# A change to a kernel

A Trainium2 kernel in Tile. Each change is traced through the code before it is run; then its result is given, and at the end why.

## The inputs

From the reference program:

~~~python
D_MODEL = 1024
BATCH = 1
SEQ = 512
DEPTH = 1
FOURIER_GROUPS = 4
FOURIER_WIDTH = D_MODEL // 2
FOURIER_GROUP_DIM = FOURIER_WIDTH // FOURIER_GROUPS
MLA_HEADS = 8
QK_NOPE_DIM = 64
QK_ROPE_DIM = 32
V_HEAD_DIM = (D_MODEL // 2) // MLA_HEADS
Q_LORA_RANK = 384
KV_LORA_RANK = 256
Q_BLOCK = 128
ROPE_THETA = 10000.0
D_FF = 2816
NORM_EPS = 1e-6
N_ADA = 9
W_IN_COLS = FOURIER_WIDTH + Q_LORA_RANK + KV_LORA_RANK + QK_ROPE_DIM + 2 * D_MODEL
SPLIT_1 = FOURIER_WIDTH
SPLIT_2 = SPLIT_1 + Q_LORA_RANK
SPLIT_3 = SPLIT_2 + KV_LORA_RANK
SPLIT_4 = SPLIT_3 + QK_ROPE_DIM
kernel_name = "hybrid_fourier_mla_macaron_adaln_encoder"
_drawn_inputs = setup_inputs
def setup_inputs(seed: int = 0) -> dict:
    key = jax.random.key(seed)
    ks = jax.random.split(key, 24)
    f32 = jnp.float32
    def w(k, shape, fan_in, gain=1.0):
        return (jax.random.normal(k, shape, f32) * (gain * fan_in ** -0.5)).astype(f32)
    def gain(k, shape):
        return 1.0 + 0.02 * jax.random.normal(k, shape, f32)
    L, D = DEPTH, D_MODEL
    x = jax.random.normal(ks[0], (BATCH, SEQ, D), f32)
    c = jax.random.normal(ks[1], (BATCH, D), f32)
    offs = jax.random.randint(ks[2], (BATCH, 1), 0, 1024, dtype=jnp.int32)
    positions = (offs + jnp.arange(SEQ, dtype=jnp.int32)[None, :]).astype(jnp.int32)
    return {
        "x": x,
        "c": c,
        "positions": positions,
        "ada_w": w(ks[3], (L, D, N_ADA * D), D, 0.2),
        "ada_b": 0.02 * jax.random.normal(ks[4], (L, N_ADA * D), f32),
        "ffn1_norm": gain(ks[5], (L, D)),
        "ffn1_w_gate": w(ks[6], (L, D, D_FF), D),
        "ffn1_w_up": w(ks[7], (L, D, D_FF), D),
        "ffn1_w_down": w(ks[8], (L, D_FF, D), D_FF),
        "mix_norm": gain(ks[9], (L, D)),
        "w_in": w(ks[10], (L, D, W_IN_COLS), D),
        "q_norm": gain(ks[11], (L, Q_LORA_RANK)),
        "w_q_up": w(ks[12], (L, Q_LORA_RANK, MLA_HEADS * (QK_NOPE_DIM + QK_ROPE_DIM)), Q_LORA_RANK),
        "kv_norm": gain(ks[13], (L, KV_LORA_RANK)),
        "w_kv_up": w(ks[14], (L, KV_LORA_RANK, MLA_HEADS * (QK_NOPE_DIM + V_HEAD_DIM)), KV_LORA_RANK),
        "w_fourier_out": w(ks[15], (L, FOURIER_WIDTH, D), FOURIER_WIDTH),
        "w_mla_out": w(ks[16], (L, MLA_HEADS * V_HEAD_DIM, D), MLA_HEADS * V_HEAD_DIM),
        "w_out": w(ks[17], (L, D, D), D),
        "ffn2_norm": gain(ks[18], (L, D)),
        "ffn2_w_gate": w(ks[19], (L, D, D_FF), D),
        "ffn2_w_up": w(ks[20], (L, D, D_FF), D),
        "ffn2_w_down": w(ks[21], (L, D_FF, D), D_FF),
        "final_norm": gain(ks[22], (D,)),
    }
def setup_inputs(seed=0):
    import zlib
    import numpy as np
    out = dict(_drawn_inputs(seed))
    spreads = {}
    factors = {'ada_b': 4.585,
     'ffn1_norm': 8.0,
     'mix_norm': 8.0,
     'q_norm': 8.0,
     'w_q_up': 8.0,
     'kv_norm': 8.0,
     'w_kv_up': 5.728,
     'w_mla_out': 5.274,
     'ffn2_norm': 64.0,
     'final_norm': 8.194}
    for name, (base, spread) in spreads.items():
        noise = np.random.default_rng([zlib.crc32(name.encode()), seed]).standard_normal(out[name].shape)
        drawn = base * np.exp(spread * noise) if base else spread * noise
        out[name] = __import__('jax').numpy.asarray(drawn.astype(out[name].dtype))
    for name, factor in factors.items():
        out[name] = (out[name] * factor).astype(out[name].dtype)
    return out
~~~

## The kernel

This version passes the check below.

~~~python
from contextlib import ExitStack
import numpy as np
import concourse.bass as bass
import concourse.tile as tile
from concourse import mybir
from concourse.masks import make_identity
from concourse._compat import with_exitstack
F32 = mybir.dt.float32
F32R = mybir.dt.float32r
I32 = mybir.dt.int32
AF = mybir.ActivationFunctionType
ALU = mybir.AluOpType
AX = mybir.AxisListType
PSUM = bass.MemoryType.PSUM
P = 128
D = 1024
S = 512
HALF = S // 2
DFF = 2816
NF = DFF // P
NC = D // P
NADA = 9
HEADS = 8
NOPE, ROPE, VD = 64, 32, 64
QR, KVR = 384, 256
FW = 512
NG = FW // P
EPS = 1e-6
SM_SCALE = float((NOPE + ROPE) ** -0.5)
PARTS = (6, 6, 6, 4)
SLOT = 1024
NSLOT = 28
NRAW = 5
NSPLIT = 6
LEAD = 3
SH1, SC1, G1, SH2, SC2, G2, SH3, SC3, G3 = range(9)
def _two_pi_parts():
    two_pi = 6.283185307179586476925286766559
    c1 = 6.28125
    c2 = float(np.float32(np.floor((two_pi - c1) * 2.0**20) / 2.0**20))
    c3 = float(np.float32(two_pi - c1 - c2 + 2.4492935982947064e-16))
    d = float(np.remainder(np.longdouble(2.0**13), np.longdouble("6.28318530717958647692528676655900577")))
    e = float(np.remainder(np.longdouble(2.0**22), np.longdouble("6.28318530717958647692528676655900577")))
    d = d - two_pi if d > np.pi else d
    e = e - two_pi if e > np.pi else e
    d1, e1 = np.round(d * 1024) / 1024, np.round(e * 1024) / 1024
    return (c1, c2, c3), (d1, d - d1), (e1, e - e1)
@with_exitstack
def encoder_layer(ctx: ExitStack, tc: tile.TileContext, a: dict):
    nc = tc.nc
    const = ctx.enter_context(tc.tile_pool(name="const", bufs=1))
    wpool = ctx.enter_context(tc.tile_pool(name="wpool", bufs=NRAW))
    flex = ctx.enter_context(tc.tile_pool(name="flex", bufs=NSLOT))
    tmp = ctx.enter_context(tc.tile_pool(name="tmp", bufs=2))
    ps = ctx.enter_context(tc.tile_pool(name="ps", bufs=4, space=PSUM))
    count = [0]
    def nm(base):
        count[0] += 1
        return f"{base}_{count[0]}"
    def pbank(tag="mm", bufs=6):
        return ps.tile([P, S], F32, tag=tag, name=nm("ps_" + tag), bufs=bufs)
    def slot():
        return flex.tile([P, 2, S], F32R, tag="f", name=nm("f"))
    def slot32():
        return flex.tile([P, 2, S], F32, tag="f", name=nm("g"))
    def fetch(src, n):
        raw = wpool.tile([P, SLOT], F32, tag="raw", name=nm("raw"))
        nc.sync.dma_start(raw[:, :n], src)
        return raw
    def split(raw, n, engine=nc.vector):
        hi = wpool.tile([P, SLOT], F32R, tag="hi", name=nm("hi"), bufs=NSPLIT)
        lo = wpool.tile([P, SLOT], F32R, tag="lo", name=nm("lo"), bufs=NSPLIT)
        nc.scalar.copy(hi[:, :n], raw[:, :n])
        engine.tensor_sub(lo[:, :n], raw[:, :n], hi[:, :n].bitcast(F32))
        return hi, lo
    def unit(src, n, engine=nc.vector):
        return split(fetch(src, n), n, engine)
    def mm3(out, lh, ll, rh, rl, first, last):
        nc.tensor.matmul(out, lhsT=lh, rhs=rh, start=first, stop=False)
        nc.tensor.matmul(out, lhsT=lh, rhs=rl, start=False, stop=False)
        nc.tensor.matmul(out, lhsT=ll, rhs=rh, start=False, stop=last)
    def split_to(hi, lo, src):
        nc.scalar.copy(hi, src)
        nc.vector.tensor_sub(lo, src, hi.bitcast(F32))
    ident = const.tile([P, P], F32, name="ident")
    ones = const.tile([P, P], F32, name="ones")
    nc.gpsimd.memset(ones, 1.0)
    first_table = const.tile([P, 1], F32, name="first_table")
    crow = slot32()[0:1]
    nc.sync.dma_start(crow, a["c"].rearrange("o (h t) -> o h t", h=2))
    x = [slot32() for _ in range(NC // 2)]
    def xs(c, lo=0, hi=S):
        return x[c // 2][:, c % 2, lo:hi]
    for i in range(NC // 2):
        nc.sync.dma_start(x[i], a["xT"][2 * i * P:2 * (i + 1) * P, :].rearrange("(c p) t -> p c t", p=P))
    make_identity(nc, ident)
    nhalf = const.tile([P, 2], F32, name="nhalf")
    nc.gpsimd.memset(nhalf, -0.5)
    cb = slot32()
    sq1 = [slot32() for _ in range(NC // 2)]
    acc1 = sq1[0][:, 0]
    mod = const.tile([P, 72], F32, name="mod")
    def ada_dot(j):
        raw = fetch(a["ada_w"][j], D)
        nc.vector.scalar_tensor_tensor(raw, raw, 1.0, cb.rearrange("p c t -> p (c t)"), op0=ALU.mult, op1=ALU.mult,
                                       accum_out=mod[:, j:j + 1])
    def inv_rms(sq, n, width, tag=("aux", 2)):
        R = pbank("aux", 2)
        los = range(0, width, HALF)
        tots, rs, dgs = [], [], []
        for lo in los:
            tot = pbank(*tag)
            for t in range(2):
                nc.tensor.matmul(tot[:, t:t + 1], lhsT=sq[:, lo + t * P:lo + (t + 1) * P], rhs=ones[:, 0:1],
                                 start=True, stop=True)
            tots.append(tot)
        for tot in tots:
            ms = tmp.tile([P, 2], F32, tag="ms", name=nm("ms"))
            nc.vector.tensor_scalar(ms, tot[:, :2], 1.0 / n, EPS, op0=ALU.mult, op1=ALU.add)
            r = tmp.tile([P, 2], F32, tag="r", name=nm("r"))
            nc.gpsimd.tensor_tensor(r, ms, nhalf, op=ALU.pow)
            rs.append(r)
        for r in rs:
            dg = tmp.tile([P, HALF], F32, tag="dg", name=nm("dg"))
            for t in range(2):
                nc.vector.tensor_scalar_mul(dg[:, t * P:(t + 1) * P], ident, r[:, t:t + 1])
            dgs.append(dg)
        for lo, dg in zip(los, dgs):
            nc.tensor.matmul(R[:, lo:lo + HALF], lhsT=ones, rhs=dg, start=True, stop=True)
        return R[:, :width]
    with tc.manual_schedule(engines={mybir.EngineType.DVE, mybir.EngineType.Activation}):
        nc.scalar.activation(first_table, ones[:, 0:1], AF.Silu)
        for i in range(NC // 2):
            for c in range(2):
                nc.scalar.activation(sq1[i][:, c], xs(2 * i + c), AF.Square)
            nc.vector.tensor_add(sq1[i][:, 0], sq1[i][:, 0], sq1[i][:, 1])
            if i:
                nc.vector.tensor_add(acc1, acc1, sq1[i][:, 0])
            if i < 2:
                p = pbank()
                nc.tensor.matmul(p, lhsT=ones[0:1, :], rhs=crow[:, i], start=True, stop=True)
                nc.scalar.activation(cb[:, i], p, AF.Silu)
        ada_dot(SC1 * NC)
        small = const.tile([P, a["small"].shape[1]], F32, name="small")
        nc.sync.dma_start(small, a["small"])
        R1 = inv_rms(acc1, D, S, ("mm", 6))
        ada_dot(SH1 * NC)
    o = 0
    cols = {}
    for name, n in (("ada_b", 72), ("n1", 8), ("nm", 8), ("n2", 8), ("nf", 8), ("qn", 3), ("kvn", 2),
                    ("freq", 1), ("phase", 1), ("sgn", 1)):
        cols[name] = small[:, o:o + n]
        o += n
    def ada_bias(j):
        nc.vector.tensor_add(mod[:, j:j + 1], mod[:, j:j + 1], cols["ada_b"][:, j:j + 1])
    def ada(j):
        ada_dot(j)
        ada_bias(j)
    def mod_of(block, c=None):
        return mod[:, block * NC:(block + 1) * NC] if c is None else mod[:, block * NC + c:block * NC + c + 1]
    G = {k: const.tile([P, NC], F32, name="G" + k) for k in ("1", "2", "3")}
    gate = {k: const.tile([P, NC], F32, name="gate" + k) for k in ("1", "3")}
    def make_G(key, norm, sc, c):
        nc.vector.scalar_tensor_tensor(G[key][:, c:c + 1], mod_of(sc, c), 1.0, cols[norm][:, c:c + 1],
                                       op0=ALU.add, op1=ALU.mult)
    class SumSq:
        def __init__(self, width):
            self.acc = tmp.tile([P, S], F32, tag="ssum", name=nm("ssum"))
            self.width, self.n = width, 0
        def add(self, src):
            w = self.width
            if self.n == 0:
                nc.scalar.activation(self.acc[:, :w], src, AF.Square)
            else:
                sq = tmp.tile([P, S], F32, tag="sq", name=nm("sq"))
                nc.scalar.activation(sq[:, :w], src, AF.Square)
                nc.vector.tensor_add(self.acc[:, :w], self.acc[:, :w], sq[:, :w])
            self.n += 1
    def scaled(c, lo, hi, R, key):
        t = tmp.tile([P, S], F32, tag="t", name=nm("t"))
        nc.vector.scalar_tensor_tensor(t[:, :hi - lo], xs(c, lo, hi), G[key][:, c:c + 1], R,
                                       op0=ALU.mult, op1=ALU.mult)
        return t[:, :hi - lo]
    def shifted(h, c, lo, hi, t, sh):
        nc.scalar.activation(h[c][:, 0, lo:hi], t, AF.Identity, bias=mod_of(sh, c))
        nc.vector.scalar_tensor_tensor(h[c][:, 1, lo:hi], t, mod_of(sh, c), h[c][:, 0, lo:hi].bitcast(F32),
                                       op0=ALU.add, op1=ALU.subtract)
    def make_h(h, lo, hi, ssq, key, sh):
        R = inv_rms(ssq.acc, D, hi - lo)
        for c in range(NC):
            shifted(h, c, lo, hi, scaled(c, lo, hi, R, key), sh)
    halves = ((0, HALF), (HALF, S))
    def ffn(h, wg, wu, wd, gk, lead, background, after):
        def hidden(pg, pu):
            sg = tmp.tile([P, S], F32, tag="sg", name=nm("sg"))
            nc.scalar.activation(sg, pg, AF.Silu)
            nc.vector.tensor_mul(sg, pu, sg)
            s = slot()
            split_to(s[:, 0], s[:, 1], sg)
            return s
        def products(f, w, out, lo, hi):
            for c in range(NC):
                cs = slice(c * P, (c + 1) * P)
                mm3(out[:, lo:hi], w[0][:, cs], w[1][:, cs], h[c][:, 0, lo:hi], h[c][:, 1, lo:hi],
                    c == 0, c == NC - 1)
        f0 = 0
        for pi, nk in enumerate(PARTS):
            act = []
            f = f0
            if pi == 0 and lead is not None:
                act += [hidden(*p) for p in lead()]
                f += LEAD
            elif pi == 0:
                w = [unit(t[i], D) for i in range(2) for t in (wg, wu)]
                out = [pbank() for _ in w]
                for lo, hi in halves:
                    for i in range(4):
                        products(f + i // 2, w[i], out[i], lo, hi)
                for i in range(2):
                    act.append(hidden(*out[2 * i:2 * i + 2]))
                f += 2
            for f in range(f, f0 + nk):
                g, u = unit(wg[f], D), unit(wu[f], D)
                pg, pu = pbank(), pbank()
                products(f, g, pg, 0, S)
                products(f, u, pu, 0, S)
                act.append(hidden(pg, pu))
                background()
            last = pi == len(PARTS) - 1
            if not last:
                for m in range(NC):
                    dh, dl = unit(wd[m, :, f0:f0 + nk, :], nk * P)
                    out = pbank()
                    for k in range(nk):
                        ks = slice(k * P, (k + 1) * P)
                        mm3(out, dh[:, ks], dl[:, ks], act[k][:, 0], act[k][:, 1], k == 0, k == nk - 1)
                    nc.vector.scalar_tensor_tensor(xs(m), out, gate[gk][:, m:m + 1], xs(m),
                                                   op0=ALU.mult, op1=ALU.add)
            else:
                units = []
                for m in range(0, NC, 2):
                    raw = wpool.tile([P, SLOT], F32, tag="raw", name=nm("raw"))
                    for j in range(2):
                        nc.sync.dma_start(raw[:, j * nk * P:(j + 1) * nk * P], wd[m + j, :, f0:f0 + nk, :])
                    units.append(split(raw, 2 * nk * P))
                for lo, hi in halves:
                    ssq = SumSq(hi - lo)
                    for m in range(NC):
                        dh, dl = units[m // 2]
                        out = pbank()
                        for k in range(nk):
                            ks = slice(((m % 2) * nk + k) * P, ((m % 2) * nk + k + 1) * P)
                            mm3(out[:, :hi - lo], dh[:, ks], dl[:, ks], act[k][:, 0, lo:hi], act[k][:, 1, lo:hi],
                                k == 0, k == nk - 1)
                        nc.vector.scalar_tensor_tensor(xs(m, lo, hi), out[:, :hi - lo], gate[gk][:, m:m + 1],
                                                       xs(m, lo, hi), op0=ALU.mult, op1=ALU.add)
                        ssq.add(xs(m, lo, hi))
                    after(lo, hi, ssq)
            f0 += nk
    h1 = [slot() for _ in range(NC)]
    def lead():
        out = [pbank() for _ in range(2 * LEAD)]
        for c in range(NC):
            if c:
                ada_dot(SC1 * NC + c)
                ada_dot(SH1 * NC + c)
            ada_bias(SC1 * NC + c)
            ada_bias(SH1 * NC + c)
            make_G("1", "n1", SC1, c)
            raw = fetch(a["lead"][c], 2 * LEAD * P)
            shifted(h1, c, 0, S, scaled(c, 0, S, R1, "1"), SH1)
            wh, wl = split(raw, 2 * LEAD * P, engine=nc.gpsimd)
            for w, part in ((wh, 0), (wh, 1), (wl, 0)):
                for i in range(2 * LEAD):
                    nc.tensor.matmul(out[i], lhsT=w[:, i * P:(i + 1) * P], rhs=h1[c][:, part],
                                     start=c == 0 and w is wh and part == 0, stop=c == NC - 1 and w is wl)
        return [out[2 * i:2 * i + 2] for i in range(LEAD)]
    half_pair = slot32()
    tq = [half_pair[:, 0], half_pair[:, 1]]
    table = slot32()[:, 0]
    smat = const.tile([64, P], F32, name="smat")
    def rope_tables():
        (c1, c2, c3), (d1, d2), (e1, e2) = _two_pi_parts()
        M0, M13, M22 = 1.5 * 2.0**23, 1.5 * 2.0**36, 1.5 * 2.0**45
        V = nc.vector
        ang, s1, s2 = slot32(), slot32(), slot32()
        A, B, C, E, F, H = ang[:, 0], ang[:, 1], s1[:, 0], s1[:, 1], s2[:, 0], s2[:, 1]
        nc.gpsimd.dma_start(smat, a["smat"])
        pos = tmp.tile([P, S], I32, tag="sg", name="pos")
        nc.gpsimd.dma_start(pos, a["positions"].broadcast_to([P, S]))
        yield
        V.tensor_copy(A, pos)
        V.tensor_scalar_mul(A, A, cols["freq"])
        V.tensor_scalar(B, A, M13, M13, op0=ALU.add, op1=ALU.subtract)
        yield
        V.tensor_sub(A, A, B)
        V.tensor_scalar(C, B, M22, M22, op0=ALU.add, op1=ALU.subtract)
        V.tensor_sub(B, B, C)
        yield
        V.tensor_scalar_mul(E, B, d2 * 2.0**-13)
        V.scalar_tensor_tensor(F, B, d1 * 2.0**-13, A, op0=ALU.mult, op1=ALU.add)
        V.scalar_tensor_tensor(A, C, e1 * 2.0**-22, F, op0=ALU.mult, op1=ALU.add)
        yield
        V.scalar_tensor_tensor(B, C, e2 * 2.0**-22, E, op0=ALU.mult, op1=ALU.add)
        V.tensor_scalar(C, A, float(1.0 / (2 * np.pi)), M0, op0=ALU.mult, op1=ALU.add)
        V.tensor_scalar(E, C, M0, None, op0=ALU.subtract)
        yield
        V.scalar_tensor_tensor(F, E, -c1, A, op0=ALU.mult, op1=ALU.add)
        V.scalar_tensor_tensor(A, E, -c2, F, op0=ALU.mult, op1=ALU.add)
        V.scalar_tensor_tensor(F, E, -c3, A, op0=ALU.mult, op1=ALU.add)
        yield
        V.tensor_add(A, F, B)
        V.tensor_scalar(C, A, cols["phase"], None, op0=ALU.add)
        V.tensor_scalar(E, C, float(np.pi), float(-2 * np.pi), op0=ALU.is_gt, op1=ALU.mult)
        yield
        V.tensor_add(F, C, E)
        V.tensor_scalar(H, F, 3.1415925, -3.1415925, op0=ALU.min, op1=ALU.max)
        nc.scalar.activation(table, H, AF.Sin, scale=cols["sgn"])
        yield
        nc.gpsimd.memset(tq[0][0:64], SM_SCALE)
        nc.gpsimd.memset(tq[1][64:128], SM_SCALE)
        V.tensor_scalar_mul(tq[0][64:128], table[64:128], SM_SCALE)
        V.tensor_scalar_mul(tq[1][0:64], table[0:64], SM_SCALE)
        yield
    def later_ada():
        for b, c in [(G1, c) for c in range(NC)] + [(b, c) for c in range(NC) for b in (SC2, SH2)] + \
                [(b, c) for b in (G2, SC3, SH3, G3) for c in range(NC)]:
            ada(b * NC + c)
            if b in (SC2, SC3):
                make_G("2" if b == SC2 else "3", "nm" if b == SC2 else "n2", b, c)
            if b in (G1, G3):
                k = "1" if b == G1 else "3"
                nc.vector.tensor_scalar_mul(gate[k][:, c:c + 1], mod_of(b, c), 0.5)
            yield
    ada_steps, rope_steps = later_ada(), rope_tables()
    calls = [0]
    def background():
        calls[0] += 1
        for _ in range(3 if calls[0] <= 3 else 2):
            next(ada_steps, None)
        if calls[0] >= 6:
            next(rope_steps, None)
    h2 = [slot() for _ in range(NC)]
    ffn(h1, a["wg1"], a["wu1"], a["wd1"], "1", lead, background,
        lambda lo, hi, ssq: make_h(h2, lo, hi, ssq, "2", SH2))
    xd = a["xd"]
    for i in range(NC // 2):
        nc.gpsimd.dma_start(xd[i], x[i])
    def in_weights(i):
        return unit(a["win"][i], D)
    def in_products(w, out, lo, hi):
        for c in range(NC):
            cs = slice(c * P, (c + 1) * P)
            mm3(out[:, lo:hi], w[0][:, cs], w[1][:, cs], h2[c][:, 0, lo:hi], h2[c][:, 1, lo:hi], c == 0, c == NC - 1)
    def in_chunk(i):
        w, out = in_weights(i), pbank()
        in_products(w, out, 0, S)
        return out
    I_KV, I_Q, I_U, I_GA, I_GB = 1, 3, 6, 10, 18
    w4 = [in_weights(i) for i in range(4)]
    o4 = [pbank() for _ in w4]
    for lo, hi in halves:
        for w, out in zip(w4, o4):
            in_products(w, out, lo, hi)
    K = [slot() for _ in range(2)]
    kt = tmp.tile([P, S], F32, tag="sg", name="kt")
    nc.vector.tensor_mul(kt[0:64], o4[0][0:64], table[0:64])
    lat = []
    kv_sq, q_sq = SumSq(S), SumSq(S)
    def keep(p, sq):
        t = slot32()
        nc.scalar.copy(t[:, 0], p)
        sq.add(t[:, 0])
        lat.append(t)
    keep(o4[1], kv_sq)
    keep(o4[2], kv_sq)
    keep(o4[3], q_sq)
    keep(in_chunk(I_Q + 1), q_sq)
    def latent(ts, sq, rank, norm):
        R = inv_rms(sq.acc, rank, S)
        for i, t in enumerate(ts):
            nc.vector.scalar_tensor_tensor(t[:, 1], t[:, 0], cols[norm][:, i:i + 1], R, op0=ALU.mult, op1=ALU.mult)
            s = slot()
            split_to(s[:, 0], s[:, 1], t[:, 1])
            yield s
    pkr = pbank()
    nc.tensor.matmul(pkr, lhsT=smat, rhs=kt[0:64], start=True, stop=True)
    split_to(K[0][64:128, 0], K[0][64:128, 1], pkr[64:128])
    split_to(K[1][0:64, 0], K[1][0:64, 1], pkr[0:64])
    kvl = list(latent(lat[:2], kv_sq, KVR, "kvn"))
    keep(in_chunk(I_Q + 2), q_sq)
    uf = []
    def fourier_in(g):
        p = in_chunk(I_U + g)
        t = tmp.tile([P, S], F32, tag="sg", name=nm("u"))
        nc.scalar.copy(t, p)
        eo = tmp.tile([P, S], F32, tag="sg", name=nm("eo"))
        nc.vector.tensor_add(eo[:, :HALF], t[:, :HALF], t[:, HALF:])
        nc.vector.tensor_sub(eo[:, HALF:], t[:, :HALF], t[:, HALF:])
        s = slot()
        split_to(s[:, 0], s[:, 1], eo)
        uf.append(s)
        next(ada_steps, None)
    fourier_in(0)
    ql = list(latent(lat[2:], q_sq, QR, "qn"))
    for g in range(1, NG):
        fourier_in(g)
    ga = [slot32() for _ in range(NC // 2)]
    gb = [slot32() for _ in range(NC // 2)]
    def gate_chunk(m):
        p = in_chunk(I_GA + m)
        nc.scalar.activation((ga if m < NC else gb)[m % NC // 2][:, m % 2], p, AF.Sigmoid)
        next(ada_steps, None)
    gate_chunk(0)
    csh, csl = unit(a["cs"], 2 * P)
    td = [unit(a["td"][s], SLOT) for s in range(2)]
    yf = []
    for g in range(NG):
        po = pbank()
        abs_ = []
        for s in range(2):
            p = pbank()
            for j in range(2):
                rs = slice(s * HALF + j * P, s * HALF + (j + 1) * P)
                mm3(p[:, j * HALF:(j + 1) * HALF], uf[g][:, 0, rs], uf[g][:, 1, rs], csh[:, :HALF], csl[:, :HALF],
                    True, True)
            ab = slot()
            split_to(ab[:, 0], ab[:, 1], p)
            abs_.append(ab)
        gate_chunk(1 + g)
        for s in range(2):
            n = 0
            for j in range(2):
                for part in range(2):
                    rs = slice(j * HALF + part * P, j * HALF + (part + 1) * P)
                    ts_ = slice(n * HALF, (n + 1) * HALF)
                    mm3(po[:, s * HALF:(s + 1) * HALF], abs_[s][:, 0, rs], abs_[s][:, 1, rs],
                        td[s][0][:, ts_], td[s][1][:, ts_], n == 0, n == 3)
                    n += 1
        y = slot()
        yv = y.rearrange("p h (m s) -> p h s m", s=2)
        pv = po.rearrange("p (s m) -> p s m", s=2)
        nc.scalar.copy(yv[:, 0], pv)
        nc.vector.tensor_sub(yv[:, 1], pv, yv[:, 0].bitcast(F32))
        yf.append(y)
    for m in range(1 + NG, 2 * NC):
        gate_chunk(m)
    for _ in ada_steps:
        pass
    v = []
    def make_values(hv):
        vw = unit(a["wv"][hv], S)
        v.append([slot() for _ in range(2)])
        for j2 in range(2):
            p = pbank()
            for j in range(2):
                js = slice((2 * j2 + j) * P, (2 * j2 + j + 1) * P)
                for k in range(2):
                    ks = slice(k * HALF, (k + 1) * HALF)
                    mm3(p[:, j * HALF:(j + 1) * HALF], kvl[k][:, 0, js], kvl[k][:, 1, js], vw[0][:, ks], vw[1][:, ks],
                        k == 0, k == 1)
            t = v[hv][j2].rearrange("p j (r d) -> p (j r) d", d=4 * VD)
            p = p.rearrange("p (r d) -> p r d", d=2 * VD)
            for src, hi, lo in ((p[:, :, :VD], t[:, :, :VD], t[:, :, VD:2 * VD]),
                                (p[:, :, VD:], t[:, :, 3 * VD:], t[:, :, 2 * VD:3 * VD])):
                split_to(hi, lo, src)
    def values(hd, j):
        cs = slice(j % 2 * S + hd % 4 * P, j % 2 * S + (hd % 4 + 1) * P)
        return v[hd // 4][j // 2].rearrange("p j n -> p (j n)")[:, cs]
    def keys(pair):
        w = unit(a["wk"][pair], 2 * P, nc.gpsimd)
        p = pbank()
        for k in range(2):
            ks = slice(k * P, (k + 1) * P)
            mm3(p, w[0][:, ks], w[1][:, ks], kvl[k][:, 0], kvl[k][:, 1], k == 0, k == 1)
        split_to(K[0][0:64, 0], K[0][0:64, 1], p[0:64])
        return p
    def odd_keys(p):
        split_to(K[1][64:128, 0], K[1][64:128, 1], p[64:128])
    def queries(hd):
        par = hd % 2
        w = unit(a["wq"][hd], 3 * P, nc.gpsimd)
        p = pbank()
        for k in range(3):
            ks = slice(k * P, (k + 1) * P)
            mm3(p, w[0][:, ks], w[1][:, ks], ql[k][:, 0], ql[k][:, 1], k == 0, k == 2)
        qt = tmp.tile([P, S], F32, tag="sg", name=nm("qt"))
        nc.vector.tensor_mul(qt, p, tq[par])
        q = slot()
        split_to(q[:, 0], q[:, 1], qt)
        return q
    class Head:
        def __init__(self, hd, q):
            self.hd, self.q = hd, q
            self.st = tmp.tile([P, 12], F32, tag="st", name=nm("st"), bufs=3)
            pr = [slot32() for _ in range(2)]
            self.pr = [pr[c // 2][:, c % 2] for c in range(4)]
            self.pts = []
        def scores(self, c):
            kh, kl = K[self.hd % 2][:, 0], K[self.hd % 2][:, 1]
            st, pr, js = self.st, self.pr[c], slice(c * P, (c + 1) * P)
            sc = pbank()
            mm3(sc, self.q[:, 0, js], self.q[:, 1, js], kh, kl, True, True)
            nc.vector.tensor_reduce(st[:, c:c + 1], sc, axis=AX.X, op=ALU.max, negate=True)
            nc.scalar.activation(pr, sc, AF.Exp, bias=st[:, c:c + 1], accum_out=st[:, 4 + c:5 + c])
            nc.vector.reciprocal(st[:, 8 + c:9 + c], st[:, 4 + c:5 + c])
            nc.gpsimd.tensor_scalar(pr, pr, st[:, 8 + c:9 + c], 1.0, op0=ALU.mult, op1=ALU.mult)
        def turned(self, j):
            if j == 0:
                self.po = pbank()
            pp = pbank("aux", 2)
            for c in range(4):
                nc.tensor.transpose(pp[:, c * P:(c + 1) * P], self.pr[c][:, j * P:(j + 1) * P], ident)
            s = slot()
            split_to(s[:, 0], s[:, 1], pp)
            self.pts.append(s)
        def product(self, j):
            w = values(self.hd, j)
            for part in range(2):
                nc.tensor.matmul(self.po, lhsT=w, rhs=self.pts[j][:, part], start=j == 0 and part == 0,
                                 stop=j == 3 and part == 1)
        def out(self):
            par, pair = self.hd % 2, self.hd // 2
            if par == 0:
                oat.append(slot())
            rows, other = slice(par * 64, par * 64 + 64), slice(64 - par * 64, 128 - par * 64)
            t = tmp.tile([P, S], F32, tag="t", name=nm("o"))
            nc.scalar.copy(t[rows], self.po[other])
            nc.vector.tensor_add(t[rows], self.po[rows], t[rows])
            split_to(oat[pair][rows, 0], oat[pair][rows, 1], t[rows])
    oat = []
    def fourier_out(m):
        wh, wl = unit(a["wfo"][m], NG * P)
        out = pbank()
        for k in range(NG):
            ks = slice(k * P, (k + 1) * P)
            mm3(out, wh[:, ks], wl[:, ks], yf[k][:, 0], yf[k][:, 1], k == 0, k == NG - 1)
        nc.vector.tensor_mul(ga[m // 2][:, m % 2], out, ga[m // 2][:, m % 2])
    def ya(m):
        return ga[m // 2][:, m % 2]
    for m in range(4):
        fourier_out(m)
    make_values(0)
    odd_keys(keys(0))
    first = Head(0, queries(0))
    fourier_out(4)
    fourier_out(5)
    for c in range(4):
        first.scores(c)
    q_next = [queries(1)]
    fourier_out(6)
    fourier_out(7)
    def attention():
        head = first
        for hd in range(HEADS):
            after = Head(hd + 1, q_next[0]) if hd + 1 < HEADS else None
            for j in range(4):
                if after:
                    after.scores(j)
                head.turned(j)
                if j:
                    head.product(j - 1)
                if j == 0 and hd + 2 < HEADS:
                    q_next[0] = queries(hd + 2)
                if j == 2 and hd == 2:
                    make_values(1)
                if j == 1 and hd + 2 < HEADS and hd % 2 == 0:
                    kp = keys(hd // 2 + 1)
            if hd + 2 < HEADS and hd % 2 == 0:
                odd_keys(kp)
            head.product(3)
            head.out()
            head = after
    attention()
    x2 = [slot32() for _ in range(NC // 2)]
    x[:] = x2
    for i in range(NC // 2):
        nc.gpsimd.dma_start(x[i], xd[i])
    ym = []
    for m in range(NC):
        wh, wl = unit(a["wmo"][m], 4 * P)
        out = pbank()
        for k in range(4):
            ks = slice(k * P, (k + 1) * P)
            mm3(out, wh[:, ks], wl[:, ks], oat[k][:, 0], oat[k][:, 1], k == 0, k == 3)
        t = tmp.tile([P, S], F32, tag="sg", name=nm("yb"))
        nc.vector.tensor_mul(t, out, gb[m // 2][:, m % 2])
        nc.gpsimd.tensor_add(t, t, ya(m))
        s = slot()
        split_to(s[:, 0], s[:, 1], t)
        ym.append(s)
    for m in range(NC):
        wh, wl = unit(a["wout"][m, :, 0:4, :], 4 * P)
        out = pbank()
        for k in range(4):
            ks = slice(k * P, (k + 1) * P)
            mm3(out, wh[:, ks], wl[:, ks], ym[k][:, 0], ym[k][:, 1], k == 0, k == 3)
        nc.vector.scalar_tensor_tensor(xs(m), out, mod_of(G2, m), xs(m), op0=ALU.mult, op1=ALU.add)
    units = []
    for m in range(0, NC, 2):
        raw = wpool.tile([P, SLOT], F32, tag="raw", name=nm("raw"))
        for j in range(2):
            nc.sync.dma_start(raw[:, j * 4 * P:(j + 1) * 4 * P], a["wout"][m + j, :, 4:8, :])
        units.append(split(raw, SLOT))
    h3 = [slot() for _ in range(NC)]
    for lo, hi in halves:
        ssq = SumSq(hi - lo)
        for m in range(NC):
            wh, wl = units[m // 2]
            out = pbank()
            for k in range(4):
                ks = slice(((m % 2) * 4 + k) * P, ((m % 2) * 4 + k + 1) * P)
                mm3(out[:, :hi - lo], wh[:, ks], wl[:, ks], ym[4 + k][:, 0, lo:hi], ym[4 + k][:, 1, lo:hi],
                    k == 0, k == 3)
            nc.vector.scalar_tensor_tensor(xs(m, lo, hi), out[:, :hi - lo], mod_of(G2, m), xs(m, lo, hi),
                                           op0=ALU.mult, op1=ALU.add)
            ssq.add(xs(m, lo, hi))
        make_h(h3, lo, hi, ssq, "3", SH3)
    def final(lo, hi, ssq):
        R = inv_rms(ssq.acc, D, hi - lo)
        for m in range(NC):
            nc.vector.scalar_tensor_tensor(xs(m, lo, hi), xs(m, lo, hi), cols["nf"][:, m:m + 1], R,
                                           op0=ALU.mult, op1=ALU.mult)
            if m % 2:
                nc.sync.dma_start(a["out"][lo // HALF, m // 2], x[m // 2][:, :, lo:hi])
    ffn(h3, a["wg2"], a["wu2"], a["wd2"], "3", None, lambda: None, final)
def _units(w, cols=None):
    w = w if cols is None else w[:, cols]
    k, m = w.shape
    return np.ascontiguousarray(w.reshape(k // P, P, m // P, P).transpose(2, 1, 0, 3))
def _chunks(v):
    return np.ascontiguousarray(v.reshape(-1, P).T)
def _constants():
    f32 = np.float32
    row = np.arange(P) % 64
    i = (np.arange(P) % 16).astype(f32)
    freq = (f32(1) / np.power(10000.0, (i * f32(2) / f32(ROPE)).astype(np.float64)).astype(f32)).astype(f32)
    phase = np.where(row < 32, f32(np.pi / 2), f32(0)).astype(f32)
    sgn = np.where((row >= 32) & (row < 48), f32(-1), f32(1)).astype(f32)
    smat = (np.arange(64)[:, None] % 32 == np.arange(P)[None, :] % 32).astype(f32)
    n = np.arange(P)
    ang = 2 * np.pi * ((n[:, None] * n[None, :]) % P) / P
    cs = np.concatenate([np.cos(ang), np.sin(ang)], axis=1).astype(f32)
    td = np.zeros((2, P, 4, HALF))
    for s in range(2):
        for j in range(2):
            t = j * P + np.arange(P)[:, None]
            k = 2 * np.arange(HALF)[None, :] + s
            ang = 2 * np.pi * ((t * k) % S) / S
            td[s, :, 2 * j] = np.cos(ang) / 256
            td[s, :, 2 * j + 1] = -np.sin(ang) / 256
    return freq, phase, sgn, smat, cs, td.reshape(2, P, 4 * HALF).astype(f32)
def kernel(**inputs):
    import concourse.bacc as bacc
    from concourse.bass_utils import run_bass_kernel_spmd
    v = {k: np.asarray(t) for k, t in inputs.items()}
    freq, phase, sgn, smat, cs, td = _constants()
    s1, s2, s3, s4 = FW, FW + QR, FW + QR + KVR, FW + QR + KVR + ROPE
    rot = np.arange(s3, s4)
    swap = np.concatenate([rot[16:], rot[:16]])
    rope = np.concatenate([rot, swap])
    win_cols = np.concatenate([rope, rope, np.arange(s2, s3), np.arange(s1, s2), np.arange(0, s1),
                               np.arange(s4, s4 + 2 * D)])
    q_cols, k_cols, v_cols = [], [], []
    for h in range(HEADS):
        q0, k0 = h * (NOPE + ROPE), h * (NOPE + VD)
        nope = np.arange(q0, q0 + NOPE)
        r = np.arange(q0 + NOPE, q0 + NOPE + ROPE)
        r = np.concatenate([r, r[16:], r[:16]])
        q_cols += [nope, r] if h % 2 == 0 else [r, nope]
        k_cols.append(np.arange(k0, k0 + NOPE))
        v_cols.append(np.arange(k0 + NOPE, k0 + NOPE + VD))
    q_cols, k_cols, v_cols = map(np.concatenate, (q_cols, k_cols, v_cols))
    small = np.concatenate([
        _chunks(v["ada_b"][0]), _chunks(v["ffn1_norm"][0]), _chunks(v["mix_norm"][0]), _chunks(v["ffn2_norm"][0]),
        _chunks(v["final_norm"]), _chunks(v["q_norm"][0]), _chunks(v["kv_norm"][0]),
        freq[:, None], phase[:, None], sgn[:, None]], axis=1)
    arrays = {
        "small": small,
        "c": v["c"],
        "positions": v["positions"],
        "xT": v["x"][0].T,
        "ada_w": v["ada_w"][0].T.reshape(NADA * NC, P, D),
        "wg1": _units(v["ffn1_w_gate"][0]), "wu1": _units(v["ffn1_w_up"][0]), "wd1": _units(v["ffn1_w_down"][0]),
        "wg2": _units(v["ffn2_w_gate"][0]), "wu2": _units(v["ffn2_w_up"][0]), "wd2": _units(v["ffn2_w_down"][0]),
        "lead": np.concatenate([v[f"ffn1_w_{k}"][0][:, f * P:(f + 1) * P] for f in range(LEAD) for k in ("gate", "up")],
                               axis=1).reshape(NC, P, 2 * LEAD * P),
        "win": _units(v["w_in"][0], win_cols),
        "wq": _units(v["w_q_up"][0], q_cols),
        "wk": _units(v["w_kv_up"][0], k_cols),
        "wv": v["w_kv_up"][0][:, v_cols].reshape(2, P, 2, HALF).transpose(2, 1, 0, 3).reshape(2, P, S),
        "wfo": _units(v["w_fourier_out"][0]),
        "wmo": _units(v["w_mla_out"][0]),
        "wout": _units(v["w_out"][0]),
        "smat": smat, "cs": cs, "td": td,
    }
    arrays = {f"in_{k}": np.ascontiguousarray(t) for k, t in arrays.items()}
    nc = bacc.Bacc("TRN2", target_bir_lowering=False, num_devices=1)
    args = {}
    for k, t in arrays.items():
        args[k[3:]] = nc.dram_tensor(k, t.shape, mybir.dt.from_np(t.dtype), kind="ExternalInput").ap()
    args["out"] = nc.dram_tensor("out_y", (2, NC // 2, P, 2, HALF), F32, kind="ExternalOutput").ap()
    args["xd"] = nc.dram_tensor("x_kept", (NC // 2, P, 2, S), F32, kind="Internal").ap()
    with tile.TileContext(nc) as tc:
        encoder_layer(tc, args)
    r = run_bass_kernel_spmd(nc, [arrays], core_ids=[0])
    y = np.asarray(r.results[0]["out_y"])
    return np.ascontiguousarray(y.transpose(0, 4, 1, 3, 2).reshape(S, D))[None]
~~~

## The check

Each version is built for the chip and then run in the instruction-level simulator with its race detector on. The run must end, and the outputs must be finite and agree with the reference within bounds. A version can fail by a data race, a semaphore race, a deadlock, NaN or inf, wrong values, a read of memory that it has not written, or a refusal by the build. The simulator fills memory that was never written with NaN and refuses most reads of bytes that still belong to an earlier tile. Tile gives a tile its slot at its first write; tiles of one tag take their slots in the order in which the code first writes them, while other ready work may be reordered; a deadlock over slots is found when the kernel is built.

## Change 1, to the kernel above

~~~diff
--- before.py
+++ after.py
@@ -29,7 +29,7 @@
 SM_SCALE = float((NOPE + ROPE) ** -0.5)
 PARTS = (6, 6, 6, 4)
 SLOT = 1024
-NSLOT = 28
+NSLOT = 30
 NRAW = 5
 NSPLIT = 6
 LEAD = 3
@@ -79,9 +79,9 @@
         nc.tensor.matmul(out, lhsT=lh, rhs=rh, start=first, stop=False)
         nc.tensor.matmul(out, lhsT=lh, rhs=rl, start=False, stop=False)
         nc.tensor.matmul(out, lhsT=ll, rhs=rh, start=False, stop=last)
-    def split_to(hi, lo, src):
+    def split_to(hi, lo, src, engine=nc.vector):
         nc.scalar.copy(hi, src)
-        nc.vector.tensor_sub(lo, src, hi.bitcast(F32))
+        engine.tensor_sub(lo, src, hi.bitcast(F32))
     ident = const.tile([P, P], F32, name="ident")
     ones = const.tile([P, P], F32, name="ones")
     nc.gpsimd.memset(ones, 1.0)
@@ -164,18 +164,17 @@
         nc.vector.scalar_tensor_tensor(G[key][:, c:c + 1], mod_of(sc, c), 1.0, cols[norm][:, c:c + 1],
                                        op0=ALU.add, op1=ALU.mult)
     class SumSq:
-        def __init__(self, width):
-            self.acc = tmp.tile([P, S], F32, tag="ssum", name=nm("ssum"))
-            self.width, self.n = width, 0
-        def add(self, src):
-            w = self.width
-            if self.n == 0:
-                nc.scalar.activation(self.acc[:, :w], src, AF.Square)
+        def __init__(self):
+            self.acc = None
+        def add(self, src, sq=None):
+            if sq is None:
+                tag = "sq" if self.acc is not None else "ssum"
+                sq = tmp.tile([P, HALF], F32, tag=tag, name=nm(tag))
+            nc.scalar.activation(sq, src, AF.Square)
+            if self.acc is None:
+                self.acc = sq
             else:
-                sq = tmp.tile([P, S], F32, tag="sq", name=nm("sq"))
-                nc.scalar.activation(sq[:, :w], src, AF.Square)
-                nc.vector.tensor_add(self.acc[:, :w], self.acc[:, :w], sq[:, :w])
-            self.n += 1
+                nc.vector.tensor_add(self.acc, self.acc, sq)
     def scaled(c, lo, hi, R, key):
         t = tmp.tile([P, S], F32, tag="t", name=nm("t"))
         nc.vector.scalar_tensor_tensor(t[:, :hi - lo], xs(c, lo, hi), G[key][:, c:c + 1], R,
@@ -244,7 +243,7 @@
                         nc.sync.dma_start(raw[:, j * nk * P:(j + 1) * nk * P], wd[m + j, :, f0:f0 + nk, :])
                     units.append(split(raw, 2 * nk * P))
                 for lo, hi in halves:
-                    ssq = SumSq(hi - lo)
+                    ssq = SumSq()
                     for m in range(NC):
                         dh, dl = units[m // 2]
                         out = pbank()
@@ -366,11 +365,11 @@
     kt = tmp.tile([P, S], F32, tag="sg", name="kt")
     nc.vector.tensor_mul(kt[0:64], o4[0][0:64], table[0:64])
     lat = []
-    kv_sq, q_sq = SumSq(S), SumSq(S)
+    kv_sq, q_sq = SumSq(), SumSq()
     def keep(p, sq):
         t = slot32()
         nc.scalar.copy(t[:, 0], p)
-        sq.add(t[:, 0])
+        sq.add(t[:, 0], t[:, 1])
         lat.append(t)
     keep(o4[1], kv_sq)
     keep(o4[2], kv_sq)
@@ -487,7 +486,7 @@
         qt = tmp.tile([P, S], F32, tag="sg", name=nm("qt"))
         nc.vector.tensor_mul(qt, p, tq[par])
         q = slot()
-        split_to(q[:, 0], q[:, 1], qt)
+        split_to(q[:, 0], q[:, 1], qt, nc.gpsimd)
         return q
     class Head:
         def __init__(self, hd, q):
@@ -527,7 +526,7 @@
             t = tmp.tile([P, S], F32, tag="t", name=nm("o"))
             nc.scalar.copy(t[rows], self.po[other])
             nc.vector.tensor_add(t[rows], self.po[rows], t[rows])
-            split_to(oat[pair][rows, 0], oat[pair][rows, 1], t[rows])
+            split_to(oat[pair][rows, 0], oat[pair][rows, 1], t[rows], nc.vector if self.hd == HEADS - 1 else nc.gpsimd)
     oat = []
     def fourier_out(m):
         wh, wl = unit(a["wfo"][m], NG * P)
@@ -538,18 +537,19 @@
         nc.vector.tensor_mul(ga[m // 2][:, m % 2], out, ga[m // 2][:, m % 2])
     def ya(m):
         return ga[m // 2][:, m % 2]
-    for m in range(4):
-        fourier_out(m)
+    fo = iter(range(NC))
+    def fill(n=1):
+        for m in [m for _, m in zip(range(n), fo)]:
+            fourier_out(m)
+    fill(2)
     make_values(0)
     odd_keys(keys(0))
     first = Head(0, queries(0))
-    fourier_out(4)
-    fourier_out(5)
+    fill(1)
     for c in range(4):
         first.scores(c)
     q_next = [queries(1)]
-    fourier_out(6)
-    fourier_out(7)
+    fill(1)
     def attention():
         head = first
         for hd in range(HEADS):
@@ -562,6 +562,8 @@
                     head.product(j - 1)
                 if j == 0 and hd + 2 < HEADS:
                     q_next[0] = queries(hd + 2)
+                if j == 3:
+                    fill()
                 if j == 2 and hd == 2:
                     make_values(1)
                 if j == 1 and hd + 2 < HEADS and hd % 2 == 0:
@@ -604,7 +606,7 @@
         units.append(split(raw, SLOT))
     h3 = [slot() for _ in range(NC)]
     for lo, hi in halves:
-        ssq = SumSq(hi - lo)
+        ssq = SumSq()
         for m in range(NC):
             wh, wl = units[m // 2]
             out = pbank()
~~~

### Trace

1. The diff, hunk by hunk.
 - `NSLOT` 28 to 30: pool `flex`, tag `f`, 4096 B a slot.
 - `split_to` gains `engine`.
 - `SumSq`: tags `ssum` and `sq` shrink to [P, HALF], or a caller's buffer is used.
 - `ffn`: `SumSq()`.
 - `keep`: the squares go to `t[:, 1]`.
 - `queries` and `out`: the low part is computed on GpSimd, except in `out` for the last head.
 - `fourier_out` is spread through `fill`, so `yf` and `mm` banks are used inside the attention.
 - `h3` loop: `SumSq()`.

2. Space in bytes per partition.
 - const: 512+512+32+32+288+448+96+64+512 = 2496.
 - wpool: 5·4096 + 12·4096 = 69632.
 - flex: 30·4096 = 122880.
 - tmp: ms 64, r 64, dg 2048, ssum 2048, sq 2048, t 4096, sg 4096, st 192 = 14656.
 - Total: 209664. The Trainium skill's SBUF page leaves about 208 KiB after the descriptor scratch, so the pools fit with about 3,200 to spare.

3. Does `SumSq` keep its widths? Both half-loops pass `xs(m, lo, hi)`, 256 wide, into [P, HALF]. `inv_rms` then reads `sq[:, lo + t * P:...]` with `lo` = 0 only. For the latents, `acc` is `lat[0][:, 1]`, 512 wide, and is read at 0..511. Every column is written by the Square activation before it is read.

4. Is `t[:, 1]` overwritten too soon? `latent` writes `t[:, 1]` from `R`, and `R` comes from matmuls that read `acc`. `lat[1][:, 1]` is read by `tensor_add(self.acc, self.acc, sq)` before that. The data chain itself orders the overwrite.

5. Are the GpSimd operands legal? In `queries`, `qt` and `q` are SBUF. In `out`, `t[rows]` and `oat` are SBUF with rows starting at 0 or 64. The PSUM page's ban on GpSimd is not met, since `self.po` is read by `nc.scalar.copy` and `nc.vector.tensor_add`.

6. Does `fill` reach every chunk? `zip(range(n), fo)` asks the range first, so no item is lost. `fill(2)` gives 0 and 1, the two `fill(1)` calls give 2 and 3, and `if j == 3: fill()` gives 4, 5, 6, 7 for `hd` = 0, 1, 2, 3. Later calls yield nothing. Each `ga` chunk is scaled before `ya`. The cost is that all four `yf` slots stay live until `hd` = 3, `j` = 3, because each `fourier_out` reads `yf[0..3]`.

7. Do the `flex` slots suffice? Held when the loop starts: K 2, `half_pair` 1, kvl 2, ql 3, ga 4, gb 4, v 2, yf 4 = 22.
 - `hd` = 0: head 0's `pr` 2 and q1 give 25. Then pr1a 26, pts0 27, q2 28, pts1 29, back to 28 after `product(0)`, pr1b 29, pts2 30. This fits. `out` adds `oat[0]`, so the base becomes 23.

8. `hd` = 1: the same walk peaks at 31 at pts2. Can something free a slot first? `head.product(1)` reads pts1 and needs no later tile. Its `po` bank was already written by `product(0)`. It can run ahead, so this excess resolves.

9. `hd` = 2: `make_values(1)` asks for two more slots with 30 held. `product(2)` releases pts2, and the fourth score of head 3 releases q3. That score needs an `mm` bank after the two value banks. Held there are `po`, `kp` and two value banks, so with the score it makes five of six. This also resolves. Afterwards v is 4, and `out` at `hd` = 2 appends `oat[1]`.

10. `hd` = 3, start. Held: K 2, `half_pair` 1, kvl 2 (`keys(3)` is still due at `hd` = 4), ql 3 (queries 5 to 7), ga 4, gb 4, v 4, yf 4 (`fourier_out(7)` is still due), oat 2 = 26. Head 3's `pr` adds 2 and q4 adds 1, giving 29. `after.scores(0)` first-writes pr4a: 30. Then `head.turned(0)` runs `s = slot()` and `split_to(s[:, 0], ...)`: a 31st tile.

11. Can any of the 30 be released without pts0?
 - Head 3's `pr`: each `turned(j)` transposes a column block of all four `pr` chunks, so both slots live until `turned(3)`. `pp = pbank("aux", 2)` has two banks. pp0 and pp1 may be filled, but pp2 needs pp0 evacuated, and that evacuation is the blocked write of pts0.
 - q4: its last reader is the fourth score of head 4. The `mm` tiles are first written in the order sc0, the bank of `queries(5)`, sc1, `po`, sc2, sc3. `po` is first written by `product(0)`, whose `rhs=self.pts[j][:, part]` is pts0. So sc2 and sc3 cannot come before pts0, and q4 stays.
 - yf: the bank of `fourier_out(7)` follows `po` in the same tag, so it is blocked too.
 - v[0]: read by products 0 to 3 of this head, all behind `po`.
 - kvl, ql, `half_pair`, K: the remaining keys, queries and scores come behind `po` as well.
 - ga, gb, oat: last read after the attention.
 - pr4a: read by the transposes of `hd` = 4.
 Nothing is released, so the write of pts0 waits for ever.

12. Cross-check on the version before: without `yf` this point holds 22 + 2 + 1 + 1 = 26 of 28. pts0 and q5 fill the pool. `po` can then be started, and the later excess drains through products and scores. Four more held tiles against two more slots is what removes that escape.

13. Weighing. The widths, overwrites, operands and space all hold. The one fault is the slot cycle at `hd` = 3: pts0 waits for a `flex` slot, and every slot waits on pts0 through the `aux` banks or through the `mm` order behind `po`. It follows from first-write order and does not depend on timing, so the build is expected to find a deadlock before any simulation.

Verdict before the run: it deadlocks (chance of passing: 4 in 100).

### Result

The version deadlocked.

~~~text
DeadlockException: Deadlock detected!
Tile f_853_5022 (needed by I-5023, InstTensorCopy from kernel.py::83) is waiting for a slot of tag 'f' of pool 'flex' (bufs=30); all of that tag's slots are held by f_516_3235, f_517_3236, f_536_3314, f_537_3318, f_560_3423, f_561_3427, f_562_3431, f_619_3706, f_630_3790, f_641_3875, f_652_3960, f_714_4391, f_715_4392, f_779_4695, f_820_4861, f_834_4921, f_835_4922, f_845_4999, g_32_165, g_587_3563, g_588_3564, g_589_3565, g_590_3566, g_591_3567, g_592_3568, g_593_3569, g_594_3570, g_809_4824, g_810_4825, g_848_5006.
Tile hi_970_5537 (needed by I-5539, InstTensorCopy from kernel.py::73) is waiting for a slot of tag 'hi' of pool 'wpool' (bufs=6); all of that tag's slots are held by hi_870_5102, hi_882_5149, hi_891_5188, hi_910_5269, hi_958_5487, hi_964_5512.
Tile ps_aux_864_5072 (needed by I-5073, InstMatmult from kernel.py::512) is waiting for a slot of tag 'aux' of pool 'ps' (bufs=2); all of that tag's slots are held by ps_aux_852_5017, ps_aux_861_5054.
Tile raw_999_5660 (needed by I-5661, InstDMACopy from kernel.py::68) is waiting for a slot of tag 'raw' of pool 'wpool' (bufs=5); all of that tag's slots are held by raw_969_5535, raw_975_5560, raw_981_5585, raw_987_5610, raw_993_5635.
If the tiles on a line above must be live at the same time, raise bufs= for their tag or give some of them another tag.
  line 706, in kernel: with tile.TileContext(nc) as tc:
~~~

## Trying a fix

Step 11 found it: f_853_5022 is pts0 at `hd` = 3, and the 30 holders include yf f_619, f_630, f_641, f_652 and pr4a g_848. `fourier_out(7)` must precede that point; one more chunk before the loop achieves this while keeping three inside the attention.

~~~diff
--- before.py
+++ after.py
@@ -550,5 +550,5 @@
         first.scores(c)
     q_next = [queries(1)]
-    fill(1)
+    fill(2)
     def attention():
         head = first
~~~

Chunks 5, 6 and 7 now fall at `hd` = 0, 1 and 2, so `yf` is released before pts0 of `hd` = 3. The base there is 22; `pr` and q4 make 25, pr4a 26, pts0 27, and the peak is 30 of 30. Space is unchanged. The tight walks of `hd` = 1 and 2 keep their order, and the message stops only after them. A later fault hidden by this one is the remaining risk. Chance of passing: 84 in 100.

The patched version passed the check.

The run confirms that finishing `fourier_out(7)` at `hd` = 2 removes the slot cycle; the patched version was not run on a chip. The patch cures the fault for the check and gives up one chunk's place inside the attention, keeping three. "must precede that point" is too strong: another holder released before pts0 could serve. The earlier `fill(1)` could have taken the added chunk. No run tested another hunk alone.

## Why change 1 failed

The rule is printed with the check: a tile gets its slot at its first write, and tiles of one tag are first written in code order. So a full tag cannot go on when every release lies behind the waiting write. Before the change every `fourier_out` ended before `attention()`, which released the `yf` tiles and left two of 28 slots free at this point.

On a chip. The build stops while the instructions are being ordered, so no program exists and nothing reaches a chip.

The trace in hindsight. The forecast before the run was right. Step 10 decided it: its 26 + 2 + 1 + 1 = 30 equals the message's list, 18 `f` and 12 `g` tiles. Step 11 holds as well, though it leaves out `v[1]`, which the products of heads 4 to 7 read. Step 3 gives `lat[0][:, 1]` as `acc` for both latents; for `q_sq` it is `lat[2][:, 1]`, which is also 512 wide. Step 9 left out pts3, which would be the 31st after `v[1]`; it fits because the transposes of `turned(3)` free head 2's two `pr` slots before its copy. The message bears out that the walks of steps 7 to 9 resolve: its holders include `v[1]`, `oat[1]` and pr4a, and it stops only at pts0 of `hd` = 3. The escape told in step 12 for the older version rests on reading alone; only that version's pass is shown.

To carry over. When a change delays the last reader of tiles in a shared slot tag, recount the held slots at each later first write, and for each holder ask whether its release must come after that write, through the data or through the order of any tag.
